# A change to a kernel

A Trainium2 kernel in Tile for eight cores. Each change is traced through the code before it is run; then its result is given, and at the end why.

## The inputs

From the reference program:

~~~python
D_MODEL = 1024
BATCH = 1
SEQ = 1024
DEPTH = 1
CHUNK = 64
Q_BLOCK = 128
SB_HEADS = 8
SB_HEAD_DIM = 64
SB_WIDTH = SB_HEADS * SB_HEAD_DIM
GLA_HEADS = 4
GLA_KEY_WIDTH = D_MODEL // 2
GLA_VALUE_WIDTH = D_MODEL
GLA_DK = GLA_KEY_WIDTH // GLA_HEADS
GLA_DV = GLA_VALUE_WIDTH // GLA_HEADS
GLA_GATE_RANK = 16
GLA_GATE_TAU = 16.0
D_FF = 4 * D_MODEL
EPS = 1e-6
SPLIT_SIZES = (SB_WIDTH, SB_WIDTH, SB_WIDTH,
               GLA_KEY_WIDTH, GLA_KEY_WIDTH, GLA_VALUE_WIDTH, GLA_VALUE_WIDTH, GLA_GATE_RANK,
               D_MODEL, D_MODEL)
D_IN = 3 * SB_WIDTH + 2 * GLA_KEY_WIDTH + 2 * GLA_VALUE_WIDTH + GLA_GATE_RANK + 2 * D_MODEL
kernel_name = 'hybrid_stickbreak_gla_sqrelu_block'
_drawn_inputs = setup_float32
def setup_float32(seed: int = 0) -> dict:
    key = jax.random.key(0)
    ks = jax.random.split(key, 16)
    f32 = jnp.float32
    def w(k, shape, fan_in):
        return jax.random.normal(k, shape, f32) * (fan_in ** -0.5)
    def gain(k, shape):
        return 1.0 + 0.02 * jax.random.normal(k, shape, f32)
    return {
        'x': jax.random.normal(ks[0], (BATCH, SEQ, D_MODEL), f32),
        'norm_mix': gain(ks[1], (DEPTH, D_MODEL)),
        'w_in': w(ks[2], (DEPTH, D_MODEL, D_IN), D_MODEL),
        'w_gate_up': w(ks[3], (DEPTH, GLA_GATE_RANK, GLA_KEY_WIDTH), GLA_GATE_RANK),
        'b_gate_up': 0.1 * jax.random.normal(ks[4], (DEPTH, GLA_KEY_WIDTH), f32),
        'gla_norm': gain(ks[5], (DEPTH, GLA_DV)),
        'w_proj_sb': w(ks[6], (DEPTH, SB_WIDTH, D_MODEL), SB_WIDTH),
        'w_proj_gla': w(ks[7], (DEPTH, GLA_VALUE_WIDTH, D_MODEL), GLA_VALUE_WIDTH),
        'w_out': w(ks[8], (DEPTH, D_MODEL, D_MODEL), D_MODEL),
        'norm_mlp': gain(ks[9], (DEPTH, D_MODEL)),
        'w_ff1': w(ks[10], (DEPTH, D_MODEL, D_FF), D_MODEL),
        'w_ff2': w(ks[11], (DEPTH, D_FF, D_MODEL), D_FF),
        'norm_final': gain(ks[12], (D_MODEL,)),
    }
def setup_float32(seed=0):
    import zlib
    import numpy as np
    out = dict(_drawn_inputs(seed))
    spreads = {}
    factors = {'norm_mix': 3.29,
     'b_gate_up': 3.939,
     'gla_norm': 8.0,
     'norm_mlp': 10.855,
     'norm_final': 8.254}
    for name, (base, spread) in spreads.items():
        noise = np.random.default_rng([zlib.crc32(name.encode()), seed]).standard_normal(out[name].shape)
        drawn = base * np.exp(spread * noise) if base else spread * noise
        out[name] = __import__('jax').numpy.asarray(drawn.astype(out[name].dtype))
    for name, factor in factors.items():
        out[name] = (out[name] * factor).astype(out[name].dtype)
    return out
def setup_inputs():
    return {k: jnp.asarray(v).astype(jnp.bfloat16) for k, v in setup_float32(0).items()}
~~~

## The kernel

This version passes the check below.

~~~python
import concourse.bass as bass
from concourse import mybir
from concourse.libnrt import ArmIdentity
from concourse.replica_groups import get_dma_mask_from_physical, logical_to_physical_core_id
F32 = mybir.dt.float32
BF = mybir.dt.bfloat16
F16 = mybir.dt.float16
ACT = mybir.ActivationFunctionType
ALU = mybir.AluOpType
GROUP = [list(range(8))]
EPS = 1e-6
CLAMP = 1e15
def input_shard_spec():
    return {
        "w_gate_up": (None, None, ("core_a", "core_b")),
        "b_gate_up": (None, ("core_a", "core_b")),
        "gla_norm": (None, "hbm"),
    }
def kernel(tc, ins, outs):
    nc = tc.nc
    sp, act, dve, pool, pe = nc.sync, nc.scalar, nc.vector, nc.gpsimd, nc.tensor
    pid = nc.sync.partition_id()
    pidp = nc.gpsimd.partition_id()
    pida = nc.scalar.partition_id()
    out = outs[0][0]
    win = ins["w_in"][0].rearrange("(k p) c -> p k c", p=128)
    xd = ins["x"][0]
    import contextlib
    st = contextlib.ExitStack()
    with st:
        keep = st.enter_context(tc.sbuf_pool(name="keep", bufs=1))
        cst = keep.tile([128, 1216], BF, name="cst")
        ident, tri, ones, causal = (cst[:, 128 * a:128 * a + 128] for a in range(4))
        tmat = cst[:, 512:1216]
        ring = st.enter_context(tc.sbuf_pool(name="ring", bufs=11))
        wsbd = ins["w_proj_sb"][0].rearrange("(k p) c -> p k c", p=128)
        wgld = ins["w_proj_gla"][0].rearrange("(k p) c -> p k c", p=128)
        woutd = ins["w_out"][0].rearrange("(k p) c -> p k c", p=128)
        wf1d = ins["w_ff1"][0].rearrange("(k p) c -> p k c", p=128)
        wf2d = ins["w_ff2"][0].rearrange("(k p) c -> p k c", p=128)
        def stream(src):
            t = ring.tile([128, 4096], BF, name="wslot")
            v = t[:].rearrange("p (k c) -> p k c", c=src.shape[2])
            sp.dma_start(out=v, in_=src)
            return v
        tg = keep.tile([128, 16, 128], BF, name="tg")
        xown = keep.tile([128, 1024], BF, name="xown")
        gnat = keep.tile([16, 128], BF, name="gnat")
        gains = keep.tile([128, 16], F32, name="gains")
        gfin = keep.tile([128, 1024], BF, name="gfin")
        pay_sb = keep.tile([128, 8, 64], BF, name="pay_sb")
        pay_gl = keep.tile([128, 8, 130], BF, name="pay_gl")
        rec_sb = keep.tile([128, 8, 64], BF, name="rec_sb")
        rec_gl = keep.tile([128, 8, 130], BF, name="rec_gl")
        nhalf = keep.tile([128, 4], F32, name="nhalf")
        xTo = keep.tile([128, 8, 128], BF, name="xTo")
        def rstd(pl, ssq, n, cols, name):
            v = pl.tile([128, cols], F32, name=name + "v")
            pool.tensor_scalar(out=v[:], in0=ssq, scalar1=1.0 / n, scalar2=EPS, op0=ALU.mult, op1=ALU.add)
            r = pl.tile([128, cols], F32, name=name + "r")
            pool.tensor_tensor(out=r[:], in0=v[:], in1=nhalf[:, 0:cols], op=ALU.pow)
            return r
        E = mybir.EngineType
        st.enter_context(tc.manual_schedule(engines={E.PE, E.Activation, E.DVE, E.Pool, E.SP}))
        with tc.sbuf_pool(name="front", bufs=1) as fr, tc.psum_pool(name="pj", bufs=4) as ppj, \
                tc.psum_pool(name="pz", bufs=2) as ppz, tc.psum_pool(name="pg", bufs=1) as ppg, contextlib.ExitStack() as fr_st:
            w = fr.tile([128, 8, 720], BF, name="w")
            xT = fr.tile([128, 8, 1024], BF, name="xT")
            gn = fr.tile([128, 128], BF, name="gn")
            gnh = fr.tile([128, 128], BF, name="gnh")
            wup = fr.tile([128, 128], BF, name="wup")
            sq = fr.tile([128, 1024], BF, name="sq")
            sk = fr.tile([128, 1024], BF, name="sk")
            rows = fr.tile([128, 8, 352], BF, name="rows")
            gq = fr.tile([128, 1024], BF, name="gq")
            gk = fr.tile([128, 1024], BF, name="gk")
            gg = fr.tile([128, 8, 128], BF, name="gg")
            lowT = fr.tile([128, 1024], BF, name="lowT")
            spg = fr.tile([128, 8, 128], F16, name="spg")
            xs_cm = tc.sbuf_pool(name="xs", bufs=1)
            xs = xs_cm.__enter__()
            xrt = xs.tile([128, 8, 1024], BF, name="xrt")
            xr = [xrt[:, b, :] for b in range(8)]
            xdb = xd.rearrange("(b p) d -> b p d", p=128)
            head = (pid // 2) * 128
            for b in range(2):
                sp.dma_start(out=xr[b], in_=xdb[b])
            sp.dma_start(out=gnat[0:8, :], in_=ins["norm_mix"][0].rearrange("(k p) -> k p", p=128))
            sp.dma_start(out=gnat[8:16, :], in_=ins["norm_mlp"][0].rearrange("(k p) -> k p", p=128))
            for b in range(2, 4):
                sp.dma_start(out=xr[b], in_=xdb[b])
            def wcols(dst, n, off):
                sp.dma_start(out=w[:, :, dst:dst + n], in_=win[:, :, off if isinstance(off, slice) else bass.ds(off, n)])
            wcols(0, 64, pid * 64)
            wcols(64, 64, pid * 64 + 512)
            for b in range(4, 8):
                sp.dma_start(out=xr[b], in_=xdb[b])
            wcols(384, 64, pid * 64 + 1024)
            wcols(704, 16, slice(4608, 4624))
            wcols(448, 128, pid * 128 + 2560)
            wcols(576, 128, pid * 128 + 3584)
            pool.memset(wup[:], 0.0)
            pool.memset(cst[:, 0:128], 1.0)
            pool.affine_select(out=cst[:, 0:128], in_=cst[:, 0:128], pattern=[[1, 128]], compare_op=ALU.is_equal, fill=0.0, base=0, channel_multiplier=-1)
            pool.memset(nhalf[:], -0.5)
            pool.memset(sk[64:128, :], 0.0)
            pool.memset(rows[:, :, 336:352], 1.0)
            sp.dma_start(out=wup[96:112, :], in_=ins["w_gate_up"][0])
            sp.dma_start(out=wup[112:113, :], in_=ins["b_gate_up"][0:1, :])
            wcols(128, 128, head + 1536)
            wcols(256, 128, head + 2048)
            sp.dma_start(out=gn[:], in_=ins["gla_norm"][0:1, :].broadcast_to([128, 128]))
            wg = [stream(win[:, :, 4624 + 512 * g:5136 + 512 * g]) for g in range(4)]
            ssq = xs.tile([128, 8], F32, name="ssq")
            r8 = fr.tile([128, 8], F32, name="r8")
            r8h = fr.tile([128, 8], BF, name="r8h")
            r8l = fr.tile([128, 8], BF, name="r8l")
            rbc = fr.tile([128, 1024], F32, name="rbc")
            KO = (0, 32, 96, 192)
            cf = fr.tile([128, 128], F32, name="cf")
            kts = [fr.tile([128, 4, 128], BF, name=f"kt{i}") for i in range(3)]
            def build_consts():
                pool.memset(tri, -1.0)
                pool.affine_select(out=tri, in_=tri, pattern=[[-1, 128]], compare_op=ALU.is_ge, fill=0.0, base=0, channel_multiplier=1)
                pool.memset(ones, -1.0)
                pool.memset(cf[:], 1.0)
                pool.affine_select(out=cf[:], in_=cf[:], pattern=[[1, 128]], compare_op=ALU.is_ge, fill=0.0, base=0, channel_multiplier=-1)
                pool.tensor_copy(out=causal, in_=cf[:])
            def build_tmat():
                for j in range(4):
                    n = 32 * j + 32
                    m = 32 * j + 15
                    pool.tensor_scalar(out=tmat[:, KO[j]:KO[j] + n], in0=cf[:, 0:n], scalar1=cf[:, m:m + 1], scalar2=0.0625, op0=ALU.subtract, op1=ALU.mult)
                    pool.tensor_scalar(out=tmat[:, 320 + 32 * j:352 + 32 * j], in0=cf[:, 32 * j:32 * j + 32], scalar1=cf[:, m:m + 1], scalar2=-0.0625, op0=ALU.subtract, op1=ALU.mult)
                pool.tensor_scalar(out=tmat[:, 448:576], in0=cf[:], scalar1=-0.0625, scalar2=None, op0=ALU.mult)
                pool.tensor_scalar(out=tmat[:, 576:704], in0=cf[:], scalar1=1.0, scalar2=0.0625, op0=ALU.subtract, op1=ALU.mult)
                for t in kts:
                    pool.memset(t[:], 0.0)
            def x_ssq(b):
                jk = xs.tile([128, 1024], BF, name="jk", bufs=2)
                if b in (0, 2, 4, 5, 6):
                    act.activation(out=jk[:], in_=xr[b], func=ACT.Square, accum_out=ssq[:, b:b + 1])
                else:
                    dve.tensor_tensor_reduce(out=jk[:], in0=xr[b], in1=xr[b], scale=1.0, scalar=0.0, op0=ALU.mult, op1=ALU.add, accum_out=ssq[:, b:b + 1])
            def x_rstd(h):
                c = slice(4 * h, 4 * h + 4)
                v = xs.tile([128, 4], F32, name="rv", bufs=2)
                pool.tensor_scalar(out=v[:], in0=ssq[:, c], scalar1=1.0 / 1024, scalar2=EPS, op0=ALU.mult, op1=ALU.add)
                pool.tensor_tensor(out=r8[:, c], in0=v[:], in1=nhalf[:], op=ALU.pow)
                pool.tensor_copy(out=r8h[:, c], in_=r8[:, c])
                pool.tensor_tensor(out=r8l[:, c], in0=r8[:, c], in1=r8h[:, c], op=ALU.subtract)
            def x_rbc(h):
                ps = ppj.tile([128, 512], F32, name="pj")
                for bb in range(4):
                    b = 4 * h + bb
                    pe.matmul(ps[:, 128 * bb:128 * bb + 128], lhsT=r8h[:, b:b + 1].broadcast_to([128, 128]), rhs=ident, start=True, stop=False)
                    pe.matmul(ps[:, 128 * bb:128 * bb + 128], lhsT=r8l[:, b:b + 1].broadcast_to([128, 128]), rhs=ident, start=False, stop=True)
                act.activation(out=rbc[:, 512 * h:512 * h + 512], in_=ps[:], func=ACT.Copy)
            def x_tr(b, banks):
                for k in range(8):
                    pe.transpose(banks[k][:, 128 * (b % 4):128 * (b % 4) + 128], xr[b][:, 128 * k:128 * k + 128], ident)
            KORD = (0, 4, 1, 5, 2, 6, 3, 7)
            def x_banks(h):
                if h:
                    lo = [ppj.tile([128, 1024], BF, name="pj") for _ in range(2)]
                else:
                    t = ppg.tile([128, 2048], BF, name="pg")
                    lo = [t[:, 0:1024], t[:, 1024:2048]]
                t = lo + [ppz.tile([128, 1024], BF, name="pz") for _ in range(2)]
                return [t[k // 2][:, 512 * (k % 2):512 * (k % 2) + 512] for k in range(8)]
            def x_evac(h, banks):
                for k in KORD:
                    dst = xT[:, k, 512 * h:512 * h + 512]
                    if k < 4:
                        act.activation(out=dst, in_=banks[k], func=ACT.Copy, scale=gains[:, k:k + 1])
                    else:
                        dve.tensor_scalar(out=dst, in0=banks[k], scalar1=gains[:, k:k + 1], scalar2=None, op0=ALU.mult)
            def proj_T(c0, n, h):
                ps = ppj.tile([128, 512], F32, name="pj")
                for k in KORD:
                    pe.matmul(ps[:n], lhsT=w[:, k, c0:c0 + n], rhs=xT[:, k, 512 * h:512 * h + 512], start=(k == 0), stop=(k == 7))
                return ps
            QK = {}
            def qk_mm(h):
                QK[h] = proj_T(0, 128, h)
            def qk_ev(h):
                ps = QK.pop(h)
                c = slice(512 * h, 512 * h + 512)
                dve.tensor_tensor(out=sk[0:64, c], in0=ps[64:128], in1=rbc[64:128, c], op=ALU.mult)
                dve.scalar_tensor_tensor(out=sq[:, c], in0=ps[:], scalar=0.125, in1=rbc[:, c], op0=ALU.mult, op1=ALU.mult)
            build_consts()
            gt = ppj.tile([128, 1024], BF, name="pj")
            warm = ppj.tile([128, 512], F32, name="pj")
            for _ in range(18):
                pe.matmul(warm[:, 0:128], lhsT=ident, rhs=ident, start=True, stop=True)
            banks = x_banks(0)
            x_tr(0, banks)
            x_ssq(0)
            x_tr(1, banks)
            x_ssq(1)
            pe.transpose(gt[:, 0:16], gnat[:], ident[0:16, 0:16])
            dve.tensor_copy(out=gains[:], in_=gt[:, 0:16])
            for b in (2, 3):
                x_tr(b, banks)
                x_ssq(b)
            x_rstd(0)
            x_evac(0, banks)
            qk_mm(0)
            x_ssq(4)
            x_rbc(0)
            x_ssq(5)
            banks = x_banks(1)
            for b in range(4, 8):
                x_tr(b, banks)
            qk_ev(0)
            x_evac(1, banks)
            x_ssq(6)
            x_ssq(7)
            x_rstd(1)
            act.activation(out=xown[:].unsqueeze(1), in_=xrt[:, bass.ds(pida, 1), :], func=ACT.Copy)
            qk_mm(1)
            xs_cm.__exit__(None, None, None)
            at = fr_st.enter_context(tc.sbuf_pool(name="at", bufs=1, reuse_waits="tile"))
            def proj_rows(b):
                ps = ppj.tile([128, 512], F32, name="pj")
                for k in range(8):
                    pe.matmul(ps[:, 0:336], lhsT=xT[:, k, 128 * b:128 * b + 128], rhs=w[:, k, 384:720], start=(k == 0), stop=(k == 7))
                dve.tensor_scalar(out=rows[:, b, 0:336], in0=ps[:, 0:336], scalar1=r8[:, b:b + 1], scalar2=None, op0=ALU.mult)
            OFF, o = {}, 0
            for hh in range(2):
                for jj in range(4 * hh + 4):
                    OFF[hh, jj] = o
                    o += 512 * hh + 512 - max(512 * hh, 128 * jj)
            spz = at.tile([128, 4608], F16, name="spz")
            wT = at.tile([128, 4608], BF, name="wT")
            def span(h, j):
                t0 = max(512 * h, 128 * j)
                return t0, 512 * h + 512 - t0
            def diag_mask(t, h, j):
                if 128 * j >= 512 * h:
                    d = t[:, OFF[h, j]:OFF[h, j] + 128]
                    pool.affine_select(out=d, in_=d, pattern=[[1, 128]], compare_op=ALU.is_gt, fill=0.0, base=0, channel_multiplier=-1)
            def sb_z(h, js):
                ps = ppz.tile([128, 512], F32, name="pz")
                o0 = OFF[h, js[0]]
                n_all = 0
                for j in js:
                    t0, n = span(h, j)
                    a = OFF[h, j] - o0
                    pe.matmul(ps[:, a:a + n], lhsT=sk[:, 128 * j:128 * j + 128], rhs=sq[:, t0:t0 + n], start=True, stop=True)
                    n_all = a + n
                act.activation(out=spz[:, o0:o0 + n_all], in_=ps[:, 0:n_all], func=ACT.Softplus)
                for j in js:
                    diag_mask(spz, h, j)
            SFX = {}
            def sb_sfx(h):
                s = None
                for j in range(4 * h + 3, 0, -1):
                    SFX[h, j] = s
                    t0, n = span(h, j)
                    nxt = at.tile([128, 512], F16, name="suf", bufs=10)
                    if s is None:
                        dve.tensor_copy(out=nxt[:, t0 - 512 * h:512], in_=spz[:, OFF[h, j]:OFF[h, j] + n])
                    else:
                        c = t0 + 128 if t0 == 128 * j else t0
                        if c > t0:
                            dve.tensor_copy(out=nxt[:, t0 - 512 * h:c - 512 * h], in_=spz[:, OFF[h, j]:OFF[h, j] + c - t0])
                        dve.tensor_tensor(out=nxt[:, c - 512 * h:512], in0=s[:, c - 512 * h:512], in1=spz[:, OFF[h, j] + c - t0:OFF[h, j] + n], op=ALU.add)
                    s = nxt
                SFX[h, 0] = s
            def sb_w(h, js):
                ps = ppz.tile([128, 512], F32, name="pz")
                o0 = OFF[h, js[0]]
                n_all = sum(span(h, j)[1] for j in js)
                for j in reversed(js):
                    t0, n = span(h, j)
                    a = OFF[h, j] - o0
                    s = SFX[h, j]
                    c = t0 + 128 if t0 == 128 * j else t0
                    has = s is not None and c < 512 * h + 512
                    pe.matmul(ps[:, a:a + n], lhsT=sk[:, 128 * j:128 * j + 128], rhs=sq[:, t0:t0 + n], start=True, stop=False)
                    pe.matmul(ps[:, a:a + n], lhsT=tri, rhs=spz[:, o0 + a:o0 + a + n], start=False, stop=not has)
                    if has:
                        pe.matmul(ps[:, a + c - t0:a + n], lhsT=ones, rhs=s[:, c - 512 * h:512], start=False, stop=True)
                act.activation(out=wT[:, o0:o0 + n_all], in_=ps[:, 0:n_all], func=ACT.Exp)
                for j in js:
                    diag_mask(wT, h, j)
            def sb_pv(h):
                ps = ppj.tile([128, 512], F32, name="pj")
                for tb in range(4 * h, 4 * h + 4):
                    for j in range(tb + 1):
                        o0 = OFF[h, j] + 128 * tb - max(512 * h, 128 * j)
                        pe.matmul(ps[:, 64 * (tb - 4 * h):64 * (tb - 4 * h) + 64], lhsT=wT[:, o0:o0 + 128], rhs=rows[:, j, 0:64], start=(j == 0), stop=(j == tb))
                dve.tensor_copy(out=pay_sb[:, 4 * h:4 * h + 4], in_=ps[:, 0:256].rearrange("p (b d) -> p b d", d=64))
            def gate_tr(h):
                pt = ppj.tile([128, 1024], BF, name="pj")
                for bb in range(4):
                    pe.transpose(pt[:, 128 * bb:128 * bb + 128], rows[:, 4 * h + bb, 224:352], ident)
                dve.tensor_copy(out=lowT[:, 512 * h:512 * h + 512], in_=pt[:, 0:512])
            def gate_pre(h):
                ps = ppj.tile([128, 512], F32, name="pj")
                for bb in range(4):
                    c0 = 512 * h + 128 * bb
                    pe.matmul(ps[:, 128 * bb:128 * bb + 128], lhsT=lowT[:, c0:c0 + 128], rhs=wup[:], start=True, stop=True)
                act.activation(out=spg[:, 4 * h:4 * h + 4], in_=ps[:].rearrange("p (b d) -> p b d", d=128), func=ACT.Softplus, scale=-1.0)
            def gqk(h, which):
                if which == 0:
                    ps = proj_T(128, 128, h)
                    dve.scalar_tensor_tensor(out=gq[:, 512 * h:512 * h + 512], in0=ps[:], scalar=128.0 ** -0.5, in1=rbc[:, 512 * h:512 * h + 512], op0=ALU.mult, op1=ALU.mult)
                else:
                    ps = proj_T(256, 128, h)
                    dve.tensor_tensor(out=gk[:, 512 * h:512 * h + 512], in0=ps[:], in1=rbc[:, 512 * h:512 * h + 512], op=ALU.mult)
            th = at.tile([128, 8, 128], BF, name="th")
            def gout_th():
                act.activation(out=th[:], in_=rows[:, :, 192:320], func=ACT.Tanh, scale=0.5)
                dve.tensor_scalar(out=gnh[:], in0=gn[:], scalar1=0.5, scalar2=None, op0=ALU.mult)
            def gout_gate(h):
                g1 = at.tile([128, 4, 128], F32, name="g1")
                dve.scalar_tensor_tensor(out=g1[:], in0=th[:, 4 * h:4 * h + 4], scalar=1.0, in1=rows[:, 4 * h:4 * h + 4, 192:320], op0=ALU.add, op1=ALU.mult)
                pool.tensor_tensor(out=gg[:, 4 * h:4 * h + 4], in0=g1[:], in1=gnh[:].unsqueeze(1).broadcast_to([128, 4, 128]), op=ALU.mult)
            F = {}
            def gla_a(c):
                if c > 7:
                    return
                ex = ppg.tile([128, 1024], F32, name="pg")
                pe.matmul(ex[:, 0:512], lhsT=spg[:, c], rhs=tmat[:, 0:512], start=True, stop=True)
                pe.matmul(ex[:, 512:704], lhsT=spg[:, c], rhs=tmat[:, 512:704], start=True, stop=True)
                fx = at.tile([128, 704], BF, name="fx", bufs=3)
                act.activation(out=fx[:], in_=ex[:, 0:704], func=ACT.Exp)
                F[c] = fx
            def gla_p(c):
                if c > 7:
                    return
                fx = F[c]
                kc = gk[:, 128 * c:128 * c + 128]
                qc = gq[:, 128 * c:128 * c + 128]
                ki = at.tile([128, 128], BF, name="ki", bufs=3)
                if c < 7:
                    dve.tensor_tensor(out=ki[:], in0=fx[:, 576:704], in1=kc, op=ALU.mult)
                dve.tensor_scalar(out=fx[:, 0:448], in0=fx[:, 0:448], scalar1=CLAMP, scalar2=None, op0=ALU.min)
                qq = at.tile([128, 2, 128], BF, name="qq", bufs=3)
                dve.tensor_tensor(out=qq[:], in0=fx[:, 320:576].rearrange("p (a b) -> p a b", b=128), in1=qc.unsqueeze(1).broadcast_to([128, 2, 128]), op=ALU.mult)
                kt = kts[c % 3]
                for j in range(4):
                    n = 32 * j + 32
                    dve.tensor_tensor(out=kt[:, j, 0:n], in0=fx[:, KO[j]:KO[j] + n], in1=kc[:, 0:n], op=ALU.mult)
                F[c] = (fx, ki, qq, kt)
            def gla_b(c):
                fx, ki, qq, kt = F[c]
                ps = ppj.tile([128, 512], F32, name="pj")
                if c < 7:
                    pe.matmul(ps[:, 128:256], lhsT=ki[:], rhs=ident, start=True, stop=True)
                    kit = at.tile([128, 128], BF, name="kit", bufs=3)
                for j in range(4):
                    pe.matmul(ps[:, 32 * j:32 * j + 32], lhsT=kt[:, j], rhs=qq[:, 0, 32 * j:32 * j + 32], start=True, stop=True)
                sc = at.tile([128, 128], BF, name="sc", bufs=3)
                dve.tensor_tensor(out=sc[:], in0=ps[:, 0:128], in1=causal, op=ALU.mult)
                if c < 7:
                    dve.tensor_copy(out=kit[:], in_=ps[:, 128:256])
                F[c] = (fx, qq, sc, kit if c < 7 else None)
            state = [None]
            def gla_c(c):
                if c < 0:
                    return
                fx, qq, sc, kit = F.pop(c)
                po = ppj.tile([128, 512], F32, name="pj")
                pe.matmul(po[:, 0:128], lhsT=sc[:], rhs=rows[:, c, 64:192], start=True, stop=(c == 0))
                if c > 0:
                    pe.matmul(po[:, 0:128], lhsT=qq[:, 1], rhs=state[0][:], start=False, stop=True)
                if c < 7:
                    pe.matmul(po[:, 128:256], lhsT=kit[:], rhs=rows[:, c, 64:192], start=True, stop=True)
                    ns = at.tile([128, 128], BF, name="st", bufs=2)
                    if c == 0:
                        dve.tensor_copy(out=ns[:], in_=po[:, 128:256])
                    else:
                        dve.scalar_tensor_tensor(out=ns[:], in0=state[0][:], scalar=fx[:, 575:576], in1=po[:, 128:256], op0=ALU.mult, op1=ALU.add)
                    state[0] = ns
                dve.tensor_tensor(out=pay_gl[:, c, 0:128], in0=po[:, 0:128], in1=gg[:, c], op=ALU.mult)
                jk = at.tile([128, 128], BF, name="jk2", bufs=2)
                sqo = at.tile([128, 1], F32, name="sqo", bufs=2)
                act.activation(out=jk[:], in_=po[:, 0:128], func=ACT.Square, accum_out=sqo[:])
                pool.tensor_copy(out=pay_gl[:, c, 128:129], in_=sqo[:])
                pool.tensor_tensor(out=pay_gl[:, c, 129:130], in0=sqo[:], in1=pay_gl[:, c, 128:129], op=ALU.subtract)
            def gates(g, ms=(0, 1, 2, 3), pl=None, nm="pj"):
                n = len(ms)
                ps = (pl or ppj).tile([128, 512], F32, name=nm)
                for i, m in enumerate(ms):
                    for k in range(8):
                        pe.matmul(ps[:, 128 * i:128 * i + 128], lhsT=wg[g][:, k, 128 * m:128 * m + 128], rhs=xTo[:, k], start=(k == 0), stop=(k == 7))
                act.activation(out=tg[:, 4 * g + ms[0]:4 * g + ms[0] + n], in_=ps[:, 0:128 * n].rearrange("p (a b) -> p a b", b=128), func=ACT.Tanh, scale=0.5)
            proj_rows(0)
            sb_z(0, [2, 3])
            proj_rows(1)
            sb_z(0, [1])
            x_rbc(1)
            qk_ev(1)
            sp.dma_start(out=gfin[:], in_=ins["norm_final"].rearrange("(o d) -> o d", o=1).broadcast_to([128, 1024]))
            wsb = stream(wsbd)
            wgl = [stream(wgld[:, 4 * g:4 * g + 4]) for g in range(2)]
            wout = [stream(woutd[:, 4 * g:4 * g + 4]) for g in range(2)]
            wf1 = [stream(wf1d[:, :, 512 * g:512 * g + 512]) for g in range(8)]
            proj_rows(2)
            sb_z(0, [0])
            proj_rows(3)
            sb_z(1, [6, 7])
            sb_sfx(0)
            gate_tr(0)
            proj_rows(4)
            sb_z(1, [5])
            gate_pre(0)
            build_tmat()
            proj_rows(5)
            sb_z(1, [4])
            proj_rows(6)
            sb_z(1, [3])
            proj_rows(7)
            sb_z(1, [2])
            gate_tr(1)
            sb_z(1, [1])
            gqk(0, 0)
            gate_pre(1)
            sb_z(1, [0])
            sb_sfx(1)
            gqk(0, 1)
            sb_w(0, [2, 3])
            gla_a(0)
            sb_w(0, [1])
            gqk(1, 0)
            gla_p(0)
            gout_th()
            gout_gate(0)
            pool.tensor_tensor(out=xTo[:], in0=xT[:, :, bass.ds(pidp * 128, 128)], in1=rbc[:, bass.ds(pidp * 128, 128)].unsqueeze(1).broadcast_to([128, 8, 128]), op=ALU.mult)
            filler = [[lambda: sb_w(0, [0]), lambda: gqk(1, 1)],
                      [lambda: gout_gate(1), lambda: sb_w(1, [6, 7]), lambda: sb_w(1, [5]), lambda: sb_w(1, [4]), lambda: sb_pv(0)],
                      [lambda: sb_w(1, [3]), lambda: sb_w(1, [2]), lambda: sb_w(1, [1])],
                      [lambda: sb_w(1, [0]), lambda: gates(0, (0, 1))],
                      [lambda: gates(0, (2, 3)), lambda: sb_pv(1), lambda: send_sb()],
                      [lambda: gates(1)],
                      [lambda: gates(2, (0,))], [lambda: gates(2, (1,))]]
            with tc.collective(replica_groups=GROUP, shared_outs=[rec_sb[:], rec_gl[:]], sems=2) as cc:
                incs = {}
                def send_sb():
                    incs[0] = cc.remote_dma_broadcast_einops(rec_sb[:], pay_sb[:], remote_sem=cc.sems[0], rearrange="R p S f -> S p R f")
                for c in range(8):
                    gla_a(c + 1)
                    gla_c(c - 1)
                    gla_b(c)
                    gla_p(c + 1)
                    for f in filler[c]:
                        f()
                gla_c(7)
                incs[1] = cc.remote_dma_broadcast_einops(rec_gl[:], pay_gl[:], remote_sem=cc.sems[1], rearrange="R p S f -> S p R f")
                cc.wait_inc(cc.sems[0], incs[0], acquire=[rec_sb[:]])
                cc.wait_inc(cc.sems[1], incs[1], acquire=[rec_gl[:]])
            gates(3, (0, 1, 2))
        with tc.sbuf_pool(name="back", bufs=1, reuse_waits="tile") as bk, tc.psum_pool(name="p1", bufs=2) as p1, \
                tc.psum_pool(name="p2", bufs=3) as p2, tc.psum_pool(name="p3", bufs=3) as p3:
            wf2 = [stream(wf2d[:, 4 * g:4 * g + 4, :]) for g in range(8)]
            oT = bk.tile([128, 12, 128], BF, name="oT")
            pt = p1.tile([128, 1024], BF, name="p1")
            for k in range(4):
                pe.transpose(pt[:, 128 * k:128 * k + 128], rec_sb[:, 2 * k:2 * k + 2].rearrange("p a d -> p (a d)"), ident)
            act.activation(out=oT[:, 0:4], in_=pt[:, 0:512].rearrange("p (a b) -> p a b", b=128), func=ACT.Copy)
            gates(2, (2, 3), p2, "p2")
            gates(3, (3,), p2, "p2")
            ma = bk.tile([128, 8, 128], F32, name="ma")
            psa = [p2.tile([128, 512], F32, name="p2") for _ in range(2)]
            def proj_sb(g):
                for m in range(4):
                    c0 = 512 * g + 128 * m
                    for k in range(4):
                        pe.matmul(psa[g][:, 128 * m:128 * m + 128], lhsT=wsb[:, k, c0:c0 + 128], rhs=oT[:, k], start=(k == 0), stop=(k == 3))
            def mul_sb(g):
                dve.scalar_tensor_tensor(out=ma[:, 4 * g:4 * g + 4], in0=tg[:, 4 * g:4 * g + 4], scalar=1.0, in1=psa[g][:].rearrange("p (a b) -> p a b", b=128), op0=ALU.add, op1=ALU.mult)
            proj_sb(0)
            ssh = bk.tile([128, 4, 2], F32, name="ssh")
            rv = rec_gl[:, :, 128:130].rearrange("p (h a) o -> p h a o", a=2)
            ssg = bk.tile([128, 4], F32, name="ssg")
            pool.tensor_tensor(out=ssh[:], in0=rv[:, :, 0], in1=rv[:, :, 1], op=ALU.add)
            pool.tensor_tensor(out=ssg[:], in0=ssh[:, :, 0], in1=ssh[:, :, 1], op=ALU.add)
            rg = rstd(bk, ssg[:], 256, 4, "rg")
            og = bk.tile([128, 8, 128], BF, name="og")
            pts = []
            for hf in range(2):
                pt = p1.tile([128, 1024], BF, name="p1")
                pts.append(pt)
                for hd in (2 * hf, 2 * hf + 1):
                    dve.tensor_scalar(out=og[:, 2 * hd:2 * hd + 2], in0=rec_gl[:, 2 * hd:2 * hd + 2, 0:128], scalar1=rg[:, hd:hd + 1], scalar2=None, op0=ALU.mult)
                    for k in (2 * hd, 2 * hd + 1):
                        pe.transpose(pt[:, 128 * (k % 4):128 * (k % 4) + 128], og[:, k], ident)
            proj_sb(1)
            act.activation(out=oT[:, 4:8], in_=pts[0][:, 0:512].rearrange("p (a b) -> p a b", b=128), func=ACT.Copy)
            dve.tensor_copy(out=oT[:, 8:12], in_=pts[1][:, 0:512].rearrange("p (a b) -> p a b", b=128))
            mul_sb(0)
            mul_sb(1)
            mixT = bk.tile([128, 8, 128], BF, name="mixT")
            mb = bk.tile([128, 8, 128], F32, name="mb")
            for g in range(4):
                psb = p2.tile([128, 512], F32, name="p2")
                for m in range(2):
                    c0 = 256 * g + 128 * m
                    for k in range(8):
                        pe.matmul(psb[:, 128 * m:128 * m + 128], lhsT=wgl[k // 4][:, k % 4, c0:c0 + 128], rhs=oT[:, 4 + k], start=(k == 0), stop=(k == 7))
                s = slice(2 * g, 2 * g + 2)
                dve.scalar_tensor_tensor(out=mb[:, s], in0=tg[:, 8 + 2 * g:10 + 2 * g], scalar=1.0, in1=psb[:, 0:256].rearrange("p (a b) -> p a b", b=128), op0=ALU.add, op1=ALU.mult)
                dve.tensor_tensor(out=mixT[:, s], in0=ma[:, s], in1=mb[:, s], op=ALU.add)
            x2 = bk.tile([128, 1024], F32, name="x2")
            x2b = bk.tile([128, 1024], BF, name="x2b")
            PARTS = [(0, 512), (512, 256), (768, 256)]
            pys = []
            h2T = bk.tile([128, 8, 128], BF, name="h2T")
            def h2_tr(a, n):
                pt = p1.tile([128, 1024], BF, name="p1")
                for k in range(a // 128, (a + n) // 128):
                    pe.transpose(pt[:, 128 * k - a:128 * k - a + 128], x2b[:, 128 * k:128 * k + 128], ident)
                k0, k1 = a // 128, (a + n) // 128
                dve.tensor_tensor(out=h2T[:, k0:k1], in0=pt[:, 0:n].rearrange("p (a b) -> p a b", b=128), in1=gains[:, 8 + k0:8 + k1].unsqueeze(2).broadcast_to([128, k1 - k0, 128]), op=ALU.mult)
            for i, (a, n) in enumerate(PARTS):
                ps = p2.tile([128, 512], F32, name="p2")
                pys.append(ps)
                for k in range(8):
                    pe.matmul(ps[:, 0:n], lhsT=mixT[:, k], rhs=wout[k // 4][:, k % 4, a:a + n], start=(k == 0), stop=(k == 7))
                dve.scalar_tensor_tensor(out=x2b[:, a:a + n], in0=ps[:, 0:n], scalar=0.5, in1=xown[:, a:a + n], op0=ALU.mult, op1=ALU.add)
                if i > 0:
                    h2_tr(*PARTS[i - 1])
                else:
                    dve.scalar_tensor_tensor(out=x2[:, a:a + n], in0=ps[:, 0:n], scalar=0.5, in1=xown[:, a:a + n], op0=ALU.mult, op1=ALU.add)
            h2_tr(*PARTS[2])
            aT = bk.tile([128, 32, 128], BF, name="aT")
            for i, (a, n) in enumerate(PARTS):
                if i == 0:
                    continue
                dve.scalar_tensor_tensor(out=x2[:, a:a + n], in0=pys[i][:, 0:n], scalar=0.5, in1=xown[:, a:a + n], op0=ALU.mult, op1=ALU.add)
            jk = bk.tile([128, 1024], BF, name="jkb")
            s2 = bk.tile([128, 1], F32, name="s2")
            act.activation(out=jk[:], in_=x2[:], func=ACT.Square, accum_out=s2[:])
            r2 = rstd(bk, s2[:], 1024, 1, "r2")
            r2s = bk.tile([128, 1], F32, name="r2s")
            pool.tensor_tensor(out=r2s[:], in0=r2[:], in1=r2[:], op=ALU.mult)
            py = [p3.tile([128, 512], F32, name="p3") for _ in range(3)]
            def ff2(fs, n):
                for f in fs:
                    a, m = PARTS[n]
                    pe.matmul(py[n][:, 0:m], lhsT=aT[:, f], rhs=wf2[f // 4][:, f % 4, a:a + m], start=(f == 0), stop=(f == 31))
            for g in range(8):
                ps = p2.tile([128, 512], F32, name="p2")
                order = [(m, k) for m in range(4) for k in range(8)]
                for m, k in order:
                    pe.matmul(ps[:, 128 * m:128 * m + 128], lhsT=wf1[g][:, k, 128 * m:128 * m + 128], rhs=h2T[:, k], start=(k == 0), stop=(k == 7))
                rl = bk.tile([128, 512], F32, name="rl", bufs=2)
                act.activation(out=rl[:], in_=ps[:], func=ACT.Relu)
                dve.tensor_tensor(out=aT[:, 4 * g:4 * g + 4].rearrange("p a b -> p (a b)"), in0=rl[:], in1=rl[:], op=ALU.mult)
                if 0 < g < 7:
                    for n in range(3):
                        ff2(range(4 * g - 4, 4 * g), n)
            xg = bk.tile([128, 1024], F32, name="xg")
            s3 = bk.tile([128, 3], F32, name="s3")
            for n in range(3):
                ff2(range(24, 28), n)
            for n in range(3):
                ff2(range(28, 32), n)
            for i, (a, m) in enumerate(PARTS):
                c = slice(a, a + m)
                dve.scalar_tensor_tensor(out=x2[:, c], in0=py[i][:, 0:m], scalar=r2s[:], in1=x2[:, c], op0=ALU.mult, op1=ALU.add)
                act.activation(out=jk[:, c], in_=x2[:, c], func=ACT.Square, accum_out=s3[:, i:i + 1])
                if i == 1:
                    dve.tensor_tensor(out=xg[:, 0:512], in0=x2[:, 0:512], in1=gfin[:, 0:512], op=ALU.mult)
            dve.tensor_tensor(out=xg[:, 512:1024], in0=x2[:, 512:1024], in1=gfin[:, 512:1024], op=ALU.mult)
            s3t = bk.tile([128, 2], F32, name="s3t")
            pool.tensor_tensor(out=s3t[:, 0:1], in0=s3[:, 0:1], in1=s3[:, 1:2], op=ALU.add)
            pool.tensor_scalar(out=s3t[:, 0:1], in0=s3t[:, 0:1], scalar1=1.0 / 1024, scalar2=EPS, op0=ALU.mult, op1=ALU.add)
            pool.tensor_scalar(out=s3t[:, 1:2], in0=s3[:, 2:3], scalar1=1.0 / 1024, scalar2=s3t[:, 0:1], op0=ALU.mult, op1=ALU.add)
            r3 = bk.tile([128, 1], F32, name="r3")
            pool.tensor_tensor(out=r3[:], in0=s3t[:, 1:2], in1=nhalf[:, 0:1], op=ALU.pow)
            yo = bk.tile([128, 1024], BF, name="yo")
            act.activation(out=yo[:, 0:384], in_=xg[:, 0:384], func=ACT.Copy, scale=r3[:])
            dve.tensor_scalar(out=yo[:, 384:512], in0=xg[:, 384:512], scalar1=r3[:], scalar2=None, op0=ALU.mult)
            dve.tensor_scalar(out=yo[:, 512:1024], in0=xg[:, 512:1024], scalar1=r3[:], scalar2=None, op0=ALU.mult)
            ga = bk.tile([128, 2, 8, 512], BF, name="ga")
            outr = out.rearrange("(r p) d -> p r d", p=128)
            ids = [ArmIdentity(k, n=128) for k in range(128)]
            with tc.collective(replica_groups=GROUP, shared_outs=[ga[:]], sems=4) as cc:
                def lanes(a, b):
                    return bin(get_dma_mask_from_physical(a.pa.phys, b.pa.phys)).count("1")
                HALF = [slice(0, 512), slice(512, 1024)]
                for arm in tc.SwitchCoreId([E.Pool, E.SP], n=128):
                    rank = arm.logical % 8
                    chip = {a.logical % 8: a for a in ids if a.logical // 8 == arm.logical // 8}
                    if rank:
                        for i, c in enumerate(HALF):
                            cc.remote_dma(ga[:, i, rank, :], yo[:, c], remote_sem=cc.sems[2 * i + rank // 4], pid=chip[0].pa.pnc, routing_id=chip[0].pa.rid,
                                          dma_engine_mask=get_dma_mask_from_physical(arm.pa.phys, chip[0].pa.phys))
                    else:
                        cc.wait_entry_barrier(synchronizes=[ga[:]])
                        sp.dma_start(out=outr[:, 0, :], in_=yo[:])
                        for i, c in enumerate(HALF):
                            for lo, hi in ((1, 4), (4, 8)):
                                cc.wait_inc(cc.sems[2 * i + lo // 4], sum(lanes(chip[r], arm) for r in range(lo, hi)), acquire=[ga[:, i, lo:hi, :]])
                                sp.dma_start(out=outr[:, lo:hi, c], in_=ga[:, i, lo:hi, :])
~~~

## The check

Each version is built for the chip and then run in the instruction-level simulator with its race detector on. The run must end, and the outputs must be finite and agree with the reference within bounds. A version can fail by a data race, a semaphore race, a deadlock, NaN or inf, wrong values, a read of memory that it has not written, or a refusal by the build. The simulator fills memory that was never written with NaN and refuses most reads of bytes that still belong to an earlier tile. Tile gives a tile its slot at its first write; tiles of one tag take their slots in the order in which the code first writes them, while other ready work may be reordered; a deadlock over slots is found when the kernel is built.

## Change 1, to the kernel above

~~~diff
--- before.py
+++ after.py
@@ -22,6 +22,8 @@
     pid = nc.sync.partition_id()
     pidp = nc.gpsimd.partition_id()
     pida = nc.scalar.partition_id()
+    pidv = nc.vector.partition_id()
+    ids = [ArmIdentity(k, n=128) for k in range(128)]
     out = outs[0][0]
     win = ins["w_in"][0].rearrange("(k p) c -> p k c", p=128)
     xd = ins["x"][0]
@@ -64,16 +66,18 @@
         st.enter_context(tc.manual_schedule(engines={E.PE, E.Activation, E.DVE, E.Pool, E.SP}))
         with tc.sbuf_pool(name="front", bufs=1) as fr, tc.psum_pool(name="pj", bufs=4) as ppj, \
                 tc.psum_pool(name="pz", bufs=2) as ppz, tc.psum_pool(name="pg", bufs=1) as ppg, contextlib.ExitStack() as fr_st:
-            w = fr.tile([128, 8, 720], BF, name="w")
+            w = fr.tile([128, 8, 592], BF, name="w")
             xT = fr.tile([128, 8, 1024], BF, name="xT")
             gn = fr.tile([128, 128], BF, name="gn")
-            gnh = fr.tile([128, 128], BF, name="gnh")
+            gnh = fr.tile([128, 128], F32, name="gnh")
             wup = fr.tile([128, 128], BF, name="wup")
             sq = fr.tile([128, 1024], BF, name="sq")
             sk = fr.tile([128, 1024], BF, name="sk")
             rows = fr.tile([128, 8, 352], BF, name="rows")
-            gq = fr.tile([128, 1024], BF, name="gq")
-            gk = fr.tile([128, 1024], BF, name="gk")
+            gown = fr.tile([128, 1024], BF, name="gown")
+            grec = fr.tile([128, 1024], BF, name="grec")
+            gx = fr.tile([128, 2, 1024], BF, name="gx")
+            gq, gk = gx[:, 0], gx[:, 1]
             gg = fr.tile([128, 8, 128], BF, name="gg")
             lowT = fr.tile([128, 1024], BF, name="lowT")
             spg = fr.tile([128, 8, 128], F16, name="spg")
@@ -95,10 +99,11 @@
             wcols(64, 64, pid * 64 + 512)
             for b in range(4, 8):
                 sp.dma_start(out=xr[b], in_=xdb[b])
-            wcols(384, 64, pid * 64 + 1024)
-            wcols(704, 16, slice(4608, 4624))
-            wcols(448, 128, pid * 128 + 2560)
-            wcols(576, 128, pid * 128 + 3584)
+            wcols(128, 128, (pid % 2) * 512 + head + 1536)
+            wcols(256, 64, pid * 64 + 1024)
+            wcols(576, 16, slice(4608, 4624))
+            wcols(320, 128, pid * 128 + 2560)
+            wcols(448, 128, pid * 128 + 3584)
             pool.memset(wup[:], 0.0)
             pool.memset(cst[:, 0:128], 1.0)
             pool.affine_select(out=cst[:, 0:128], in_=cst[:, 0:128], pattern=[[1, 128]], compare_op=ALU.is_equal, fill=0.0, base=0, channel_multiplier=-1)
@@ -107,8 +112,6 @@
             pool.memset(rows[:, :, 336:352], 1.0)
             sp.dma_start(out=wup[96:112, :], in_=ins["w_gate_up"][0])
             sp.dma_start(out=wup[112:113, :], in_=ins["b_gate_up"][0:1, :])
-            wcols(128, 128, head + 1536)
-            wcols(256, 128, head + 2048)
             sp.dma_start(out=gn[:], in_=ins["gla_norm"][0:1, :].broadcast_to([128, 128]))
             wg = [stream(win[:, :, 4624 + 512 * g:5136 + 512 * g]) for g in range(4)]
             ssq = xs.tile([128, 8], F32, name="ssq")
@@ -219,12 +222,23 @@
             x_rstd(1)
             act.activation(out=xown[:].unsqueeze(1), in_=xrt[:, bass.ds(pida, 1), :], func=ACT.Copy)
             qk_mm(1)
+            with tc.collective(replica_groups=GROUP, shared_outs=[grec[:]], sems=2) as cc:
+                for h in range(2):
+                    c = slice(512 * h, 512 * h + 512)
+                    ps = proj_T(128, 128, h)
+                    act.activation(out=gown[:, c], in_=ps[:], func=ACT.Copy)
+                    for arm in tc.SwitchCoreId([E.Pool], n=128):
+                        sib = next(a for a in ids if a.logical == arm.logical ^ 1)
+                        mask = get_dma_mask_from_physical(arm.pa.phys, sib.pa.phys)
+                        cc.remote_dma(grec[:, c], gown[:, c], remote_sem=cc.sems[h], pid=sib.pa.pnc, routing_id=sib.pa.rid, dma_engine_mask=mask)
+                for h in range(2):
+                    cc.wait_inc(cc.sems[h], bin(mask).count("1"), acquire=[grec[:, 512 * h:512 * h + 512]])
             xs_cm.__exit__(None, None, None)
             at = fr_st.enter_context(tc.sbuf_pool(name="at", bufs=1, reuse_waits="tile"))
             def proj_rows(b):
                 ps = ppj.tile([128, 512], F32, name="pj")
                 for k in range(8):
-                    pe.matmul(ps[:, 0:336], lhsT=xT[:, k, 128 * b:128 * b + 128], rhs=w[:, k, 384:720], start=(k == 0), stop=(k == 7))
+                    pe.matmul(ps[:, 0:336], lhsT=xT[:, k, 128 * b:128 * b + 128], rhs=w[:, k, 256:592], start=(k == 0), stop=(k == 7))
                 dve.tensor_scalar(out=rows[:, b, 0:336], in0=ps[:, 0:336], scalar1=r8[:, b:b + 1], scalar2=None, op0=ALU.mult)
             OFF, o = {}, 0
             for hh in range(2):
@@ -303,17 +317,16 @@
                     c0 = 512 * h + 128 * bb
                     pe.matmul(ps[:, 128 * bb:128 * bb + 128], lhsT=lowT[:, c0:c0 + 128], rhs=wup[:], start=True, stop=True)
                 act.activation(out=spg[:, 4 * h:4 * h + 4], in_=ps[:].rearrange("p (b d) -> p b d", d=128), func=ACT.Softplus, scale=-1.0)
-            def gqk(h, which):
-                if which == 0:
-                    ps = proj_T(128, 128, h)
-                    dve.scalar_tensor_tensor(out=gq[:, 512 * h:512 * h + 512], in0=ps[:], scalar=128.0 ** -0.5, in1=rbc[:, 512 * h:512 * h + 512], op0=ALU.mult, op1=ALU.mult)
-                else:
-                    ps = proj_T(256, 128, h)
-                    dve.tensor_tensor(out=gk[:, 512 * h:512 * h + 512], in0=ps[:], in1=rbc[:, 512 * h:512 * h + 512], op=ALU.mult)
+            def gx_own(h):
+                c = slice(512 * h, 512 * h + 512)
+                pool.tensor_tensor(out=gx[:, bass.ds(pidp % 2, 1), c], in0=gown[:, c].unsqueeze(1), in1=rbc[:, c].unsqueeze(1), op=ALU.mult)
+            def gx_rec(h):
+                c = slice(512 * h, 512 * h + 512)
+                dve.tensor_tensor(out=gx[:, bass.ds(1 - pidv % 2, 1), c], in0=grec[:, c].unsqueeze(1), in1=rbc[:, c].unsqueeze(1), op=ALU.mult)
             th = at.tile([128, 8, 128], BF, name="th")
             def gout_th():
                 act.activation(out=th[:], in_=rows[:, :, 192:320], func=ACT.Tanh, scale=0.5)
-                dve.tensor_scalar(out=gnh[:], in0=gn[:], scalar1=0.5, scalar2=None, op0=ALU.mult)
+                dve.tensor_scalar(out=gnh[:], in0=gn[:], scalar1=0.5 * 128.0 ** -0.5, scalar2=None, op0=ALU.mult)
             def gout_gate(h):
                 g1 = at.tile([128, 4, 128], F32, name="g1")
                 dve.scalar_tensor_tensor(out=g1[:], in0=th[:, 4 * h:4 * h + 4], scalar=1.0, in1=rows[:, 4 * h:4 * h + 4, 192:320], op0=ALU.add, op1=ALU.mult)
@@ -378,7 +391,7 @@
                 dve.tensor_tensor(out=pay_gl[:, c, 0:128], in0=po[:, 0:128], in1=gg[:, c], op=ALU.mult)
                 jk = at.tile([128, 128], BF, name="jk2", bufs=2)
                 sqo = at.tile([128, 1], F32, name="sqo", bufs=2)
-                act.activation(out=jk[:], in_=po[:, 0:128], func=ACT.Square, accum_out=sqo[:])
+                act.activation(out=jk[:], in_=po[:, 0:128], func=ACT.Square, scale=128.0 ** -0.5, accum_out=sqo[:])
                 pool.tensor_copy(out=pay_gl[:, c, 128:129], in_=sqo[:])
                 pool.tensor_tensor(out=pay_gl[:, c, 129:130], in0=sqo[:], in1=pay_gl[:, c, 128:129], op=ALU.subtract)
             def gates(g, ms=(0, 1, 2, 3), pl=None, nm="pj"):
@@ -404,6 +417,8 @@
             proj_rows(3)
             sb_z(1, [6, 7])
             sb_sfx(0)
+            gx_own(0)
+            gx_own(1)
             gate_tr(0)
             proj_rows(4)
             sb_z(1, [5])
@@ -417,23 +432,24 @@
             sb_z(1, [2])
             gate_tr(1)
             sb_z(1, [1])
-            gqk(0, 0)
             gate_pre(1)
             sb_z(1, [0])
             sb_sfx(1)
-            gqk(0, 1)
+            gx_rec(0)
             sb_w(0, [2, 3])
             gla_a(0)
             sb_w(0, [1])
-            gqk(1, 0)
+            sb_w(0, [0])
             gla_p(0)
             gout_th()
             gout_gate(0)
+            sb_pv(0)
+            sb_w(1, [6, 7])
             pool.tensor_tensor(out=xTo[:], in0=xT[:, :, bass.ds(pidp * 128, 128)], in1=rbc[:, bass.ds(pidp * 128, 128)].unsqueeze(1).broadcast_to([128, 8, 128]), op=ALU.mult)
-            filler = [[lambda: sb_w(0, [0]), lambda: gqk(1, 1)],
-                      [lambda: gout_gate(1), lambda: sb_w(1, [6, 7]), lambda: sb_w(1, [5]), lambda: sb_w(1, [4]), lambda: sb_pv(0)],
-                      [lambda: sb_w(1, [3]), lambda: sb_w(1, [2]), lambda: sb_w(1, [1])],
-                      [lambda: sb_w(1, [0]), lambda: gates(0, (0, 1))],
+            filler = [[lambda: gout_gate(1), lambda: sb_w(1, [5]), lambda: sb_w(1, [4])],
+                      [lambda: sb_w(1, [3]), lambda: sb_w(1, [2]), lambda: gx_rec(1)],
+                      [lambda: sb_w(1, [1]), lambda: sb_w(1, [0])],
+                      [lambda: gates(0, (0, 1))],
                       [lambda: gates(0, (2, 3)), lambda: sb_pv(1), lambda: send_sb()],
                       [lambda: gates(1)],
                       [lambda: gates(2, (0,))], [lambda: gates(2, (1,))]]
@@ -578,7 +594,6 @@
             dve.tensor_scalar(out=yo[:, 512:1024], in0=xg[:, 512:1024], scalar1=r3[:], scalar2=None, op0=ALU.mult)
             ga = bk.tile([128, 2, 8, 512], BF, name="ga")
             outr = out.rearrange("(r p) d -> p r d", p=128)
-            ids = [ArmIdentity(k, n=128) for k in range(128)]
             with tc.collective(replica_groups=GROUP, shared_outs=[ga[:]], sems=4) as cc:
                 def lanes(a, b):
                     return bin(get_dma_mask_from_physical(a.pa.phys, b.pa.phys)).count("1")
~~~

### Trace

1. The hunks in diff order.
   - `pidv` and an early `ids` are added; the late `ids` is deleted.
   - `w` shrinks from 720 to 592 columns. `gnh` becomes F32. `gq` and `gk` become planes of `gx`; `gown` and `grec` are new.
   - The `wcols` destinations move. One 128-column load now picks q or k by `pid % 2`.
   - A third collective (2 semaphores, shared `grec`) exchanges halves with the sibling, using two more `pj` tiles.
   - `proj_rows` reads `w[:, k, 256:592]`.
   - `gqk` gives way to `gx_own` (Pool) and `gx_rec` (DVE).
   - The factor 128^-0.5 moves into `gnh` and the `Square`.
   - The call order and `filler` are rearranged.

2. Columns. Old `w` 384:720 held 64 + 128 + 128 + 16 = 336. The new loads are 256:320, 320:448, 448:576 and 576:592, the same order and 336 wide. The low-rank columns still land in `rows` 320:336. `gate_tr` transposes 224:352, so they land on partitions 96:112, where `wup` has its weights.

3. Does each core load the right matrix? For pid 4, `head` is 256 and the offset is 1792, a q column. For pid 5, `head` is 256 and the offset is 512+256+1536 = 2304 = 2048+256, the matching k column. Even cores write `gx_own` to plane 0 = `gq`, and odd cores to plane 1 = `gk`. `gx_rec` uses `1 - pidv % 2`, the other plane. Both planes are written on every core, and `arm.logical ^ 1` pairs 4 with 5.

4. Is the scale kept? q is now unscaled, so the scores, `state[0]`'s contribution and `po` are larger by 128^0.5 ≈ 11.3. The state itself uses k and v, not q. `gg` takes 0.5·128^-0.5 through `gnh`, so `pay_gl[:, c, 0:128]` is the old value. `Square` with scale 128^-0.5 gives the old sum of squares, so `EPS` keeps its weight. `CLAMP` acts on `fx`, not on q. The extra bf16 rounding in `gown` is of ordinary size.

5. Are new operands legal? `gx_own` reads `gown`, `rbc` and writes `gx`, all SBUF, so Pool touches no PSUM; the Trainium skill (PSUM page) forbids that only for PSUM operands. `gx_rec` has two SBUF inputs both starting at partition 0, one quadrant. The ACT copy reads one PSUM bank. Shapes are [128,1,512] on all sides. `gx[:, 0]` sliced as `gk[:, 128*c:...]` stays [128,128].

6. Who writes before the reads? `gx_own(1)` needs `rbc` 512:1024, written by `x_rbc(1)` after `sb_z(0, [1])`, earlier in the code. `gx_rec(0)` precedes `gla_p(0)`. Chunks 0 to 3 use half 0. `gla_p(4)` is called in trip c=3, while `gx_rec(1)` ends filler 1, trip c=1. Chunk 7 is at c=6. All are ordered after both writers, which touch a tracked tile.

7. Moved work. `sb_w(0, [0])` now precedes `sb_pv(0)`, so `wT` spans of h=0 are complete. `sb_w(1, [6, 7])` comes after `sb_sfx(1)`. h=1 ends with `sb_w(1, [0])` in filler 2, before `sb_pv(1)` in filler 4. `gout_gate(1)` in filler 0 precedes `gla_c(4)` in trip 5. `xTo` is made before `gates(0, (0, 1))`. All close.

8. Exchange. On each core the code sends h=0, then h=1, and only then waits on either, so no core waits before its own sends. Each semaphore has one sender: `remote_sem=cc.sems[h]`. `acquire` covers each half of `grec`, and `gx_rec` reads only that half. `grec` has no earlier use, so no late read can meet the incoming write. `gown` is only read after its ACT copy, by the DMA and by Pool.

9. The wait count. `mask` survives the arm loop, so every core waits for the popcount of the last arm's mask (127 to 126). Could another pair use a different number of lanes? Every pair is logical 2k with 2k+1, the same relation throughout, whereas the final gather mixes distances and therefore sums per arm. The function is not printed, and no line shows a pair differing.

10. PSUM slots. `pj` has 4 buffers. `qk_mm(1)` holds one until `qk_ev(1)`, after `x_rbc(1)`. Between now come own0, own1, rows 0, rows 1 and rbc1, five tiles. Under strict rotation, the fourth after `QK[1]` would return to its slot: own0, own1, rows 0, then rows 1 waiting for `qk_ev(1)`, which follows `x_rbc(1)` behind rows 1 on PE. That would be a cycle. Does the allocator rotate? Slots are described as taken from a free pool at first write. own0 is freed by its ACT copy, which needs only its own matmuls, so rows 1 takes that slot; own1 frees by its ACT copy and rows 0 by DVE, and one of the two serves `x_rbc(1)`. Three slots suffice, so the cycle does not form under that description.

11. SBUF, bytes per partition.
   - `keep`: 2432+4096+2048+256+64+2048+1024+2080+1024+2080+32+2048 = 19232.
   - `ring`: 11·8192 = 90112.
   - `front`: `w` 9472, `xT` 16384, `gn`/`gnh`/`wup` 1024, `sq`/`sk` 4096, `rows` 5632, `gown`/`grec` 4096, `gx` 4096, `gg`/`lowT`/`spg` 6144, the three r8 tiles 96, `rbc` 4096, `cf` 512, `kts` 3072, in all 58720.
   - `at`: `spz`/`wT` 18432, `suf` 10240, `th` 2048, `g1` 2048, `fx` 4224, `ki` 768, `qq` 1536, `kit` 768, `sc` 768, `st` 512, `jk2` 512, `sqo` 64, in all 41920.

   The sum is 209984. The Trainium skill (SBUF page) gives about 208 KiB usable, so about 2,800 remain. `xs` is smaller than `at`, about 20.6 KB. It fits, narrowly.

12. Pool neighbours. If the waits sit on Pool, the later `diag_mask` calls only start later, and nothing a sibling needs for its sends follows them. `xs` closes after the collective, and `at` takes its waits per tile. The early `ids` serves both collectives.

13. Forecast. Columns, planes, scales and order all close. The riskiest new access is the DVE read of `grec` in `gx_rec`, closed by `cc.wait_inc(cc.sems[h], ..., acquire=[grec[:, 512 * h:512 * h + 512]])`. Residual risks are the leaked `mask`, the slot policy for `pj` and the narrow SBUF margin. A pass is the likelier result.

Verdict before the run: it passes the check (chance of passing: 69 in 100).

### Result

The version failed with a semaphore race.

~~~text
concourse.bass_interp.WorkerRaceCondition: Worker process crashed during simulation: 1 (exit code 1), 2 (exit code 1), 3 (exit code 1), 4 (exit code 1), 5 (exit code 1), 6 (exit code 1), 7 (exit code 1), 8 (exit code 1)
Worker 1 raised bass_rust.SemaphoreRace: core 7 (I-943) increments semaphore 255:monotonic_255 from 16 to 18 and is ordered neither after Pool (I-385)'s wait for it >= 16 nor after core 0 (I-368) (incremented it to 2), core 7 (I-368) (incremented it to 4), core 3 (I-368) (incremented it to 6), core 5 (I-368) (incremented it to 8), core 1 (I-368) (incremented it to 10), core 6 (I-368) (incremented it to 12), core 2 (I-368) (incremented it to 14), core 4 (I-368) (incremented it to 16), which that wait counted: on hardware it may land first and be what that wait saw instead.
(The other workers' errors are in this exception's `raised`, and on stderr.)
~~~

## Trying a fix

Worker 1 reports that Pool's wait (I-385) for `monotonic_255` >= 16 counted I-368 from eight cores, 2 each. Core 7's I-943 raises it to 18, ordered after neither. Likely these are the entry signals of the new `grec` collective, and I-943 is that of the `rec_sb`/`rec_gl` collective. The former sends only to `arm.logical ^ 1`, so core 7's receipt proves only its sibling's entry wait; a distant core may still be waiting when core 7 signals again. The added `with tc.collective(replica_groups=GROUP, shared_outs=[grec[:]], sems=2) as cc:` set it off. A repair must order another entry round after every core's wait, or remove that round. One collective for exchange and broadcasts removes it, and its all-to-all broadcasts precede the `ga` round. Four distinct semaphores keep the counts apart.

~~~diff
--- before.py
+++ after.py
@@ -223,17 +223,18 @@
             act.activation(out=xown[:].unsqueeze(1), in_=xrt[:, bass.ds(pida, 1), :], func=ACT.Copy)
             qk_mm(1)
-            with tc.collective(replica_groups=GROUP, shared_outs=[grec[:]], sems=2) as cc:
-                for h in range(2):
-                    c = slice(512 * h, 512 * h + 512)
-                    ps = proj_T(128, 128, h)
-                    act.activation(out=gown[:, c], in_=ps[:], func=ACT.Copy)
-                    for arm in tc.SwitchCoreId([E.Pool], n=128):
-                        sib = next(a for a in ids if a.logical == arm.logical ^ 1)
-                        mask = get_dma_mask_from_physical(arm.pa.phys, sib.pa.phys)
-                        cc.remote_dma(grec[:, c], gown[:, c], remote_sem=cc.sems[h], pid=sib.pa.pnc, routing_id=sib.pa.rid, dma_engine_mask=mask)
-                for h in range(2):
-                    cc.wait_inc(cc.sems[h], bin(mask).count("1"), acquire=[grec[:, 512 * h:512 * h + 512]])
             xs_cm.__exit__(None, None, None)
             at = fr_st.enter_context(tc.sbuf_pool(name="at", bufs=1, reuse_waits="tile"))
+            cc_st = contextlib.ExitStack()
+            cc = cc_st.enter_context(tc.collective(replica_groups=GROUP, shared_outs=[grec[:], rec_sb[:], rec_gl[:]], sems=4))
+            for h in range(2):
+                c = slice(512 * h, 512 * h + 512)
+                ps = proj_T(128, 128, h)
+                act.activation(out=gown[:, c], in_=ps[:], func=ACT.Copy)
+                for arm in tc.SwitchCoreId([E.Pool], n=128):
+                    sib = next(a for a in ids if a.logical == arm.logical ^ 1)
+                    mask = get_dma_mask_from_physical(arm.pa.phys, sib.pa.phys)
+                    cc.remote_dma(grec[:, c], gown[:, c], remote_sem=cc.sems[h], pid=sib.pa.pnc, routing_id=sib.pa.rid, dma_engine_mask=mask)
+            for h in range(2):
+                cc.wait_inc(cc.sems[h], bin(mask).count("1"), acquire=[grec[:, 512 * h:512 * h + 512]])
             def proj_rows(b):
                 ps = ppj.tile([128, 512], F32, name="pj")
@@ -454,8 +455,8 @@
                       [lambda: gates(1)],
                       [lambda: gates(2, (0,))], [lambda: gates(2, (1,))]]
-            with tc.collective(replica_groups=GROUP, shared_outs=[rec_sb[:], rec_gl[:]], sems=2) as cc:
+            with cc_st:
                 incs = {}
                 def send_sb():
-                    incs[0] = cc.remote_dma_broadcast_einops(rec_sb[:], pay_sb[:], remote_sem=cc.sems[0], rearrange="R p S f -> S p R f")
+                    incs[0] = cc.remote_dma_broadcast_einops(rec_sb[:], pay_sb[:], remote_sem=cc.sems[2], rearrange="R p S f -> S p R f")
                 for c in range(8):
                     gla_a(c + 1)
@@ -466,7 +467,7 @@
                         f()
                 gla_c(7)
-                incs[1] = cc.remote_dma_broadcast_einops(rec_gl[:], pay_gl[:], remote_sem=cc.sems[1], rearrange="R p S f -> S p R f")
-                cc.wait_inc(cc.sems[0], incs[0], acquire=[rec_sb[:]])
-                cc.wait_inc(cc.sems[1], incs[1], acquire=[rec_gl[:]])
+                incs[1] = cc.remote_dma_broadcast_einops(rec_gl[:], pay_gl[:], remote_sem=cc.sems[3], rearrange="R p S f -> S p R f")
+                cc.wait_inc(cc.sems[2], incs[0], acquire=[rec_sb[:]])
+                cc.wait_inc(cc.sems[3], incs[1], acquire=[rec_gl[:]])
             gates(3, (0, 1, 2))
         with tc.sbuf_pool(name="back", bufs=1, reuse_waits="tile") as bk, tc.psum_pool(name="p1", bufs=2) as p1, \
~~~

One entry round now serves the exchange and both broadcasts. Before the `ga` round each core has received every peer's broadcast, sent after that peer's entry wait, so the old increment pattern cannot recur. `at` opens before the collective and closes after it, so nesting holds and SBUF totals stay. Risks are the long collective spanning a switch, the lane count taken from the last arm, and a slot or value fault hidden behind the race. A pass is somewhat likelier than not. Chance of passing: 77 in 100.

The patched version passed the check.

The run confirms that one entry round for exchange and broadcasts cures the race; the patched version was not run on a chip. The pairwise exchange stays, but gives up its own collective and now shares entry with `rec_sb` and `rec_gl`. Moving `xs_cm.__exit__` and `at` ahead was not tested alone. "A repair must order another entry round after every core's wait, or remove that round" is too strict: order after the increments which that wait counted is enough, and a separate barrier counter would also do. `mask` still comes from the last arm.

## Why change 1 failed

The deciding rule comes from the message: an increment is safe after the wait or after the increments which that wait counted. Here `cc.wait_inc` adds no such order between rounds for a distant core: its count holds only the sibling's increments.

The passing kernel's first collective is all-to-all, and `r3`, Pool's last work before the final collective, depends on `rec_sb` and `rec_gl`. If the barrier increment keeps Pool's order, reaching the last barrier there shows that every peer passed the first.

On a chip only the checker objects: assuming core 7's Pool runs in order, it increments again only after its own >= 16, when all eight cores have entered, so an early count lets nobody through too soon (not run).

The trace in hindsight. Step 8 went wrong. It says "Each semaphore has one sender: `remote_sem=cc.sems[h]`" and counts only those two, never the barrier's own semaphore. The printed `cc.wait_entry_barrier(synchronizes=[ga[:]])` shows that collectives have an entry barrier, and the change puts three collectives over one `GROUP` behind it. Asking what a core must have heard from all eight before the next `tc.collective` would have exposed the gap; the patched version has two collectives again, the first with all-to-all traffic.

Step 8 also speaks of a core that "waits", and step 12 puts the waits on Pool only conditionally; by default `cc.wait_inc` holds no engine. Step 13 inherits the omission: it says that order closes, and it names a `grec` read as riskiest.

The recounts hold: 336 columns, 209984 bytes, about 2,800 remaining, five `pj` tiles. The run reached simulation, so the build found no slot deadlock and no shortage of space.

To carry over. When a collective with only pairwise traffic is inserted before another collective whose entry barrier counts on the same semaphore, check that something orders every core's next entry-barrier increment after every other core's wait on the previous one, or after the increments which that wait counted, not just for the sibling; otherwise put both transfers into one collective, or make sure that the two barriers use different semaphores.
